# A change to a kernel

A Trainium2 kernel in raw Bass. Each change is traced through the code before it is run; then its result is given, and at the end why.

## The inputs

From the reference program:

~~~python
D_MODEL = 1024
BATCH = 1
SEQ = 256
DEPTH = 2
MIX_A = 512
SGU_GROUPS = 4
SGU_DG = MIX_A // SGU_GROUPS
CHUNK = 128
N_Q_HEADS = 8
N_KV_HEADS = 2
HEAD_DIM = 64
GQ = N_Q_HEADS // N_KV_HEADS
MIX_B = N_Q_HEADS * HEAD_DIM
MIX_WIDTH = MIX_A + MIX_B
WINDOW = 128
BLOCK = 128
N_BUCKETS = 32
MAX_DISTANCE = 128
D_FF = 2816
IN_COLS = 2 * MIX_A + MIX_B + 2 * N_KV_HEADS * HEAD_DIM
EPS = 1e-6
NEG_INF = -1e30
kernel_name = "hybrid_sgu_swa_macaron_encoder"
_drawn_inputs = setup_inputs
def setup_inputs(seed: int = 0) -> dict:
    key = jax.random.key(seed)
    ks = jax.random.split(key, 20)
    f = jnp.float32
    nrm = lambda k, shape, scale: jax.random.normal(k, shape, f) * scale
    gain = lambda k, shape: 1.0 + 0.05 * jax.random.normal(k, shape, f)
    return {
        "x": jax.random.normal(ks[0], (BATCH, SEQ, D_MODEL), f),
        "ffn1_norm": gain(ks[1], (DEPTH, D_MODEL)),
        "ffn1_w_in": nrm(ks[2], (DEPTH, D_MODEL, 2 * D_FF), D_MODEL ** -0.5),
        "ffn1_w_out": nrm(ks[3], (DEPTH, D_FF, D_MODEL), D_FF ** -0.5),
        "mix_norm": gain(ks[4], (DEPTH, D_MODEL)),
        "w_mix_in": nrm(ks[5], (DEPTH, D_MODEL, IN_COLS), D_MODEL ** -0.5),
        "sgu_norm": gain(ks[6], (DEPTH, MIX_A)),
        "sgu_w": nrm(ks[7], (DEPTH, SGU_GROUPS, CHUNK, CHUNK), 0.5 * CHUNK ** -0.5),
        "sgu_b": gain(ks[8], (DEPTH, SGU_GROUPS, CHUNK)),
        "q_norm": gain(ks[9], (DEPTH, HEAD_DIM)),
        "k_norm": gain(ks[10], (DEPTH, HEAD_DIM)),
        "sink": nrm(ks[11], (DEPTH, N_Q_HEADS), 0.5),
        "rel_bias": nrm(ks[12], (N_BUCKETS, N_Q_HEADS), 0.5),
        "w_mix_out": nrm(ks[13], (DEPTH, MIX_WIDTH, D_MODEL), MIX_WIDTH ** -0.5),
        "ffn2_norm": gain(ks[14], (DEPTH, D_MODEL)),
        "ffn2_w_in": nrm(ks[15], (DEPTH, D_MODEL, 2 * D_FF), D_MODEL ** -0.5),
        "ffn2_w_out": nrm(ks[16], (DEPTH, D_FF, D_MODEL), D_FF ** -0.5),
    }
def setup_inputs(seed=0):
    import zlib
    import numpy as np
    out = dict(_drawn_inputs(seed))
    spreads = {}
    factors = {'sgu_norm': 3.929, 'q_norm': 8.0, 'k_norm': 8.0, 'sink': 8.0}
    for name, (base, spread) in spreads.items():
        noise = np.random.default_rng([zlib.crc32(name.encode()), seed]).standard_normal(out[name].shape)
        drawn = base * np.exp(spread * noise) if base else spread * noise
        out[name] = __import__('jax').numpy.asarray(drawn.astype(out[name].dtype))
    for name, factor in factors.items():
        out[name] = (out[name] * factor).astype(out[name].dtype)
    return out
~~~

## The kernel

This version passes the check below. Parts that the changes do not touch are left out, as marked.

~~~python
from contextlib import ExitStack
import numpy as np
import concourse.bass as bass
from concourse import mybir
F32 = mybir.dt.float32
F32R = mybir.dt.float32r
BF16 = mybir.dt.bfloat16
ACT = mybir.ActivationFunctionType
ALU = mybir.AluOpType
AX_X = mybir.AxisListType.X
P = 128
EPS = 1e-6
NEG_INF = -1e30
WINDOW = 128
N_BUCKETS = 32
MAX_DISTANCE = 128
SLOTS = 6
RAW = 3
UNIT = 2048
FC = 256
LAYER_POS = 78
EMPTY = 44
BIAS_AFTER = 6
LAYER_UNITS = LAYER_POS - 1
FFN_BASE = (0, 45)
POS_KV, POS_Q, POS_V, POS_U, POS_OUT = 33, 34, 36, 38, 40
OUT_TILES = (4, 6, 0, 2)
RAW_UNITS = tuple(len([p for p in range(LAYER_POS) if p % RAW == r and p != EMPTY]) for r in range(RAW))
def nth(p):
    return p if p < EMPTY else p - 1
def pos_in(f, c, u):
    return FFN_BASE[f] + (u if c == 0 else 3 * c - 1 + u)
def pos_out(f, c):
    return FFN_BASE[f] + (3 * c + 4 if c < 10 else 32)
def bucket_of(rel):
    nb = N_BUCKETS // 2
    n = np.abs(rel)
    exact = nb // 2
    large = exact + (np.log(np.maximum(n, 1).astype(np.float32) / exact)
                     / np.log(MAX_DISTANCE / exact) * (nb - exact)).astype(np.int32)
    return (rel > 0).astype(np.int32) * nb + np.where(n < exact, n, np.minimum(large, nb - 1))
def runs_of_buckets():
    rel = np.arange(-WINDOW, WINDOW + 1)
    b = bucket_of(rel)
    cuts = [0] + [i for i in range(1, len(b)) if b[i] != b[i - 1]] + [len(b)]
    return [(int(rel[a]), int(rel[z - 1]) + 1, int(b[a])) for a, z in zip(cuts, cuts[1:])]
FILLS = ["ws", "k0", "q0", "k1", "q1", "p0a", "p0b", "p1a", "p1b", "p2a", "p2b", "o0", "p3a", "p3b", "a0", "o1", "a1"]
BY_ACT = [n for n in FILLS if not n.endswith("b")]
BY_DVE = [n for n in FILLS if n.endswith("b") or n[0] in "kqoa"]
PROJ = ["KV", "Q", "V", "U"]
TAKEN = ["KV0", "Q0", "KV1", "Q1", "V0", "V1", "U0", "U1"]
NORMED = ["K0", "Q0", "K1", "Q1", "V0", "V1"]
def encoder(nc, x, ffn1_norm, ffn1_w_in, ffn1_w_out, mix_norm, w_mix_in, sgu_norm, sgu_w, sgu_b,
            q_norm, k_norm, sink, rel_bias, w_mix_out, ffn2_norm, ffn2_w_in, ffn2_w_out, out):
    _, S, D = x.shape
    DEPTH = ffn1_w_in.shape[0]
    DFF = ffn1_w_out.shape[1]
    NCH = DFF // FC
    MIX_A = sgu_norm.shape[1]
    NG = sgu_w.shape[1]
    HD = q_norm.shape[1]
    NH = sink.shape[1]
    KT = D // P
# ... lines 64 to 70 left out
    RELS = 2 * S - 1
    bias_rows = nc.dram_tensor("bias_rows", (NH, P, RELS), F32, kind="Internal").ap()
    with ExitStack() as ctx:
        def sb(name, shape, dt=F32):
            return ctx.enter_context(nc.sbuf_tensor(name, shape, dt))
        def bank(name):
            return ctx.enter_context(nc.psum_tensor(name, [P, 512], F32))
        def sem(name):
            return ctx.enter_context(nc.semaphore(name))
        raw = sb("raw", [P, RAW, UNIT])
        w_hi = sb("w_hi", [P, SLOTS, UNIT], F32R)
        w_lo = sb("w_lo", [P, SLOTS, UNIT], F32R)
        xs = sb("xs", [P, 2, D])
        xT_hi = sb("xT_hi", [P, KT, S], F32R)
        xT_lo = sb("xT_lo", [P, KT, S], F32R)
        hT_hi = sb("hT_hi", [P, 2, 2, S], F32R)
        hT_lo = sb("hT_lo", [P, 2, 2, S], F32R)
# ... lines 88 to 107 left out
        ident = sb("ident", [P, P])
        NROW = 60
# ... lines 110 to 112 left out
        G_Q, G_K, G_B = 3 * KT, 3 * KT + 1, 3 * KT + 2
# ... lines 114 to 128 left out
        U = [bank("U0"), bank("U1")]
        acc = [[bank("C0"), bank("C1")], [bank("D0"), bank("D1")]]
        C0, C1 = acc[0]
        TR = [bank("TR0"), bank("TR1")]
        PROJ_BANK = {"KV0": U[0], "KV1": U[1], "Q0": C0, "Q1": C1, "V0": U[0], "V1": U[1],
                     "U0": acc[1][0], "U1": U[0]}
        PV, SG = acc[1][1], U[1]
# ... lines 136 to 150 left out
        lo_ready = sem("lo_ready")
        units_used = sem("units_used")
        gu_ready = sem("gu_ready")
        silu_done = sem("silu_done")
        h_done = sem("h_done")
        hT_psum = sem("hT_psum")
        hT_hi_done = sem("hT_hi_done")
        hT_lo_done = sem("hT_lo_done")
        acc_ready = sem("acc_ready")
        half_sum = sem("half_sum")
        x_new = sem("x_new")
# ... lines 162 to 164 left out
        xT_lo_done = sem("xT_lo_done")
# ... lines 166 to 189 left out
        def n_unit(L, p, j=0):
            return L * LAYER_UNITS + j * 6 + (nth(p) + 1)
        def n_used(L, p, j=0):
            return L * LAYER_UNITS + j * 6 + (SLOTS + nth(p) + 1)
        def n_slot_free(L, p, j=0):
            if p < SLOTS:
                return L * LAYER_UNITS + (p + 1)
            return n_used(L, p - SLOTS if p - SLOTS != EMPTY else p - 2 * SLOTS, j)
        def n_raw_free(L, p, j=0):
            if p < RAW:
                return L * LAYER_UNITS + (p + 1)
            q = p - RAW if p - RAW != EMPTY else p - 2 * RAW
            return L * LAYER_UNITS + j * 6 + (RAW + nth(q) + 1)
        def n_loaded(L, p, j=0):
            k = p // RAW - (1 if p > EMPTY and p % RAW == EMPTY % RAW else 0)
            return L * (32 * RAW_UNITS[p % RAW]) + j * 64 + 32 * (k + 1)
        def n_ffn(L, f, c, t, j=0):
            return L * (4 * NCH) + j * 4 + (2 * NCH * f + 2 * c + t + 1)
        def n_gu(L, f, c, j=0):
            return L * (2 * NCH) + j * 2 + (NCH * f + c + 1)
        def n_tran(L, q, t, half):
            return L * 12 + (4 * q + 2 * t + half + 1)
        def n_x_new(L, ph, t, half):
            return L * 12 + (4 * (ph + 1) + 2 * t + half + 1)
        def n_inv(L, q, t):
            return L * 6 + (2 * q + t + 1)
        def n_of(L, names, name):
            return L * len(names) + (names.index(name) + 1)
        block = ctx.enter_context(nc.Block())
        @block.sync
        def _(sp):
            def load(L, p, parts, j=0):
                sp.wait_ge(lo_ready, n_raw_free(L, p, j))
                sp.sem_inc(turns_sp, 1)
                dst = raw[:, p % RAW, :]
                for d, s in parts(dst):
                    sp.dma_start(d, s).then_inc(unit_loaded[p % RAW], 16)
            def load_in(L, f, c, u, j=0):
                def parts(dst):
                    d = dst.rearrange("p (k g n) -> p k g n", k=4, g=2)
                    for g in range(2):
                        cols = bass.ds(j * (2 * FC) + (g * DFF + c * FC), FC)
                        yield d[:, :, g, :], w_in[f][bass.ds(L, 1), :, 4 * u:4 * u + 4, cols][0]
                load(L, pos_in(f, c, u), parts, j)
            def load_out(L, f, c, j=0):
                def parts(dst):
                    for kk in range(2):
                        yield (dst[:, kk * D:(kk + 1) * D],
                               w_out[f][bass.ds(L, 1), :, bass.ds(j * 4 + (2 * c + kk), 1), :][0, :, 0, :])
                load(L, pos_out(f, c), parts, j)
            def load_mix(L, p, col, width, k0):
                def parts(dst):
                    n = UNIT // width // 2
                    d = dst.rearrange("p (k n) -> p k n", n=width)
                    for i in range(2):
                        yield (d[:, i * n:(i + 1) * n, :],
                               mix_in[bass.ds(L, 1), :, k0 + i * n:k0 + (i + 1) * n, col:col + width][0])
                load(L, p, parts)
            def load_mix_out(L, i):
                def parts(dst):
                    for kk in range(2):
                        yield dst[:, kk * D:(kk + 1) * D], mix_out[bass.ds(L, 1), :, OUT_TILES[i] + kk, :][0]
                load(L, POS_OUT + i, parts)
            def ffn_weights(L, f):
                def chunk(c, j=0):
                    load_in(L, f, c + 1, 0, j)
                    load_in(L, f, c + 1, 1, j)
                    load_out(L, f, c, j)
# ... lines 258 to 292 left out
            def step(ins, L=0, count=True):
                nonlocal steps
                steps += 1
                ins.then_inc(pool_step, 1)
                pool.wait_ge(pool_step, L * per_layer + steps)
# ... lines 298 to 312 left out
            def rsqrt(L, dst, src, tmp, n, width):
                pool.sem_inc(turns_pool, 1)
                step(pool.tensor_scalar(tmp, src, 1.0 / n, EPS, ALU.mult, ALU.add), L)
                return pool.tensor_tensor(dst, tmp, mhalf[:, 0:width], ALU.pow)
            def inverse_rms(L, q, t):
                pool.wait_ge(ms_done, n_inv(L, q, t))
                rsqrt(L, inv[:, t:t + 1], ms[:, t:t + 1], mean[:, 30 + t:31 + t], D, 1).then_inc(inv_done, 1)
            def squares(L, name, src, n):
                if name != "K0":
                    pool.wait_ge(sums_done, n_of(L, NORMED, NORMED[NORMED.index(name) - 1]))
                pool.wait_ge(proj_taken, n_of(L, TAKEN, name.replace("K", "KV")))
                pool.tensor_tensor(sq[:, 0:n], src, src, ALU.mult).then_inc(sq_done, 1)
            def norm(L, name, c0, groups, n):
                pool.wait_ge(sums_done, n_of(L, NORMED, name))
                return rsqrt(L, rstd[:, c0:c0 + groups], sums[:, c0:c0 + groups], mean[:, c0:c0 + groups], n, groups)
# ... lines 328 to 366 left out
        def _(act):
            def split(L, p, j=0):
                act.wait_ge(unit_loaded[p % RAW], n_loaded(L, p, j))
                act.wait_ge(units_used, n_slot_free(L, p, j))
                a = 0
                if p < 2:
                    a = UNIT // 2
                    act.activation(w_hi[:, p, 0:a], raw[:, p, 0:a], ACT.Copy).then_inc(half_hi, 1)
                act.activation(w_hi[:, p % SLOTS, a:], raw[:, p % RAW, a:], ACT.Copy).then_inc(hi_ready, 1)
            def silu(L, f, c, t, j=0):
                if t == 0:
                    act.wait_ge(gu_ready, n_gu(L, f, c, j))
                else:
                    act.wait_ge(units_used, n_used(L, pos_in(f, c, 1), j))
                if c == 0:
                    act.wait_ge(inv_done, n_inv(L, 2 * f, t))
                else:
                    act.wait_ge(h_done, n_ffn(L, f, c - 1, t, j))
                act.activation(gate[:, t, :], U[t][:, 0:FC], ACT.Silu, scale=inv[:, t:t + 1]).then_inc(silu_done, 1)
            def take_hT(L, f, c, t, j=0):
                act.wait_ge(hT_psum, n_ffn(L, f, c, t, j))
                act.activation(hT_hi[:, c % 2, :, t * P:(t + 1) * P],
                               TR[t][:, 0:FC].rearrange("p (k n) -> p k n", k=2), ACT.Copy).then_inc(hT_hi_done, 1)
            def sum_squares(L, ph, t):
                if ph < 0:
                    act.wait_ge(x_loaded[t], 16)
                else:
                    act.wait_ge(x_new, n_x_new(L, ph, t, 1))
                if ph >= 0 or t == 1:
                    act.wait_ge(ms_done, n_inv(L, ph + 1, t) - 1)
                act.activation(sq[:, :].bitcast(BF16), xs[:, t, :], ACT.Square, accum_out=ms[:, t:t + 1]).then_inc(ms_done, 1)
            def take_xT(L, q, t):
                for half in range(2):
                    act.wait_ge(xg_done, n_tran(L, q, t, half))
                    act.activation(xT_hi[:, 4 * half:4 * half + 4, t * P:(t + 1) * P],
                                   xg[:, half, :].rearrange("p (k n) -> p k n", k=4), ACT.Copy).then_inc(xT_hi_done, 1)
            def ffn(L, f, after):
                def chunk(c, j=0):
                    if c > 0:
                        silu(L, f, c - 1, 1, j)
                    split(L, pos_in(f, c + 1, 0), j)
                    if c > 0:
                        take_hT(L, f, c - 1, 0, j)
                        take_hT(L, f, c - 1, 1, j)
                    silu(L, f, c, 0, j)
                    split(L, pos_in(f, c + 1, 1), j)
                    split(L, pos_out(f, c), j)
                chunk(0)
                with act.Fori(0, 4) as j:
                    chunk(1, j)
                    chunk(2, j)
                chunk(9)
                silu(L, f, 9, 1)
                split(L, pos_out(f, 10))
                take_hT(L, f, 9, 0)
                take_hT(L, f, 9, 1)
                silu(L, f, 10, 0)
                if after is not None:
                    split(L, after[0])
                silu(L, f, 10, 1)
                take_hT(L, f, 10, 0)
                if after is None:
                    with act.If(L < DEPTH - 1):
                        split(L + 1, 0)
                        split(L + 1, 1)
                else:
                    split(L, after[1])
                take_hT(L, f, 10, 1)
                sum_squares(L, 2 * f, 0)
                if after is None:
                    with act.If(L < DEPTH - 1):
                        take_xT(L, 3, 0)
                else:
                    take_xT(L, 1, 0)
                    split(L, after[2])
                sum_squares(L, 2 * f, 1)
            def take(L, name, dst, func, width):
                t = int(name[-1])
                if t == 0:
                    act.wait_ge(proj_ready, n_of(L, PROJ, name[:-1]))
                else:
                    last = {"KV": POS_KV, "Q": POS_Q + 1, "V": POS_V + 1, "U": POS_U + 1}[name[:-1]]
                    act.wait_ge(units_used, n_used(L, last))
                if name[:-1] == "KV":
                    act.wait_ge(inv_done, n_inv(L, 1, t))
                act.activation(dst, PROJ_BANK[name][:, 0:width], func, scale=inv[:, t:t + 1]).then_inc(proj_taken, 1)
            def evacuate(L, name, dst, width=512, scale=1.0):
                n = FILLS.index(name)
                act.wait_ge(tr_filled, n_of(L, FILLS, name))
                src = TR[n % 2][:, 0:width]
                if len(dst.shape) == 3:
                    src = src.rearrange("p (k n) -> p k n", k=dst.shape[1])
                act.activation(dst, src, ACT.Copy, scale=scale).then_inc(tr_act, 1)
            def exps(L, r):
                t, half = divmod(r, 2)
                act.wait_ge(scores_biased, L * 4 + (r + 1))
                for i in range(4):
                    c = t * NH + 4 * half + i
                    act.activation(sc[:, r % 2, i, :], sc[:, r % 2, i, :], ACT.Exp, bias=nmx[:, c:c + 1],
                                   accum_out=den[:, c:c + 1])
                c = t * NH + 4 * half
                act.activation(esink[:, c:c + 4], sd[:, c:c + 4], ACT.Exp).then_inc(probs_ready, 1)
# ... lines 469 to 523 left out
        def _(dve):
            steps = 0
            per_layer = 0
            def step(ins, L=0):
                nonlocal steps
                steps += 1
                ins.then_inc(dve_step, 1)
                dve.wait_ge(dve_step, L * per_layer + steps)
            def split(L, p, j=0):
                a = 0
                if p < 2:
                    a = UNIT // 2
                    dve.wait_ge(half_hi, L * 2 + (p + 1))
                    dve.tensor_tensor(w_lo[:, p, 0:a], raw[:, p, 0:a], w_hi[:, p, 0:a].bitcast(F32),
                                      ALU.subtract).then_inc(half_lo, 1)
                dve.wait_ge(hi_ready, n_unit(L, p, j))
                dve.tensor_tensor(w_lo[:, p % SLOTS, a:], raw[:, p % RAW, a:], w_hi[:, p % SLOTS, a:].bitcast(F32),
                                  ALU.subtract).then_inc(lo_ready, 1)
            def mul(L, f, c, t, j=0):
                dve.wait_ge(silu_done, n_ffn(L, f, c, t, j))
                dve.scalar_tensor_tensor(out=h[:, t, :], in0=U[t][:, FC:2 * FC], scalar=inv[:, t:t + 1],
                                         in1=gate[:, t, :], op0=ALU.mult, op1=ALU.mult).then_inc(h_done, 1)
            def take_hT(L, f, c, t, j=0):
                dve.wait_ge(hT_hi_done, n_ffn(L, f, c, t, j))
                cols = slice(t * P, (t + 1) * P)
                dve.tensor_tensor(hT_lo[:, c % 2, :, cols], TR[t][:, 0:FC].rearrange("p (k n) -> p k n", k=2),
                                  hT_hi[:, c % 2, :, cols].bitcast(F32), ALU.subtract).then_inc(hT_lo_done, 1)
            def residual(L, ph, t):
                if t == 0:
                    dve.wait_ge(acc_ready, L * 3 + (ph + 1))
                elif ph == 1:
                    dve.wait_ge(units_used, n_used(L, POS_OUT + 3))
                else:
                    dve.wait_ge(half_sum, L * 2 + (ph // 2 + 1))
                for half in range(2):
                    if t == 1 and half == 1 and ph != 1:
                        dve.wait_ge(units_used, n_used(L, pos_out(ph // 2, 10)))
                        dve.sem_inc(turns_dve, 1)
                    xh = xs[:, t, half * 512:(half + 1) * 512]
                    dve.scalar_tensor_tensor(out=xh, in0=acc[t][half][:, :], scalar=1.0 if ph == 1 else 0.5, in1=xh,
                                             op0=ALU.mult, op1=ALU.add).then_inc(x_new, 1)
            def take_xT(L, q, t):
                g0 = {0: 2 * KT, 1: 0, 2: KT, 3: 2 * KT}[q]
                for half in range(2):
                    dve.wait_ge(xT_psum, n_tran(L, q, t, half))
                    gain = gcur[:, g0 + 4 * half:g0 + 4 * half + 4].unsqueeze(2).to_broadcast([P, 4, P])
                    dve.tensor_tensor(xg[:, half, :].rearrange("p (k n) -> p k n", k=4),
                                      TR[half][:, :].rearrange("p (k n) -> p k n", k=4), gain, ALU.mult).then_inc(xg_done, 1)
                for half in range(2):
                    dve.wait_ge(xT_hi_done, n_tran(L, q, t, half))
                    ks, cols = slice(4 * half, 4 * half + 4), slice(t * P, (t + 1) * P)
                    dve.tensor_tensor(xT_lo[:, ks, cols], xg[:, half, :].rearrange("p (k n) -> p k n", k=4),
                                      xT_hi[:, ks, cols].bitcast(F32), ALU.subtract).then_inc(xT_lo_done, 1)
            def layer_gains(L):
                for c, src in ((0, 2 * KT), (KT, 4 * KT), (2 * KT, KT)):
                    dve.tensor_copy(gcur[:, c:c + KT], gall[:, bass.ds(L * KT + src, KT)])
                dve.tensor_scalar(gcur[:, G_Q:G_Q + 1], gall[:, bass.ds(L + 48, 1)], float(HD) ** -0.5, None, ALU.mult)
                dve.tensor_copy(gcur[:, G_K:G_K + 1], gall[:, bass.ds(L + 50, 1)])
                step(dve.tensor_copy(gcur[:, G_B:G_B + NG], gall[:, bass.ds(L * NG + 52, NG)]), L)
            def ffn(L, f, after):
                def chunk(c, j=0):
                    if c > 0:
                        mul(L, f, c - 1, 1, j)
                    split(L, pos_in(f, c + 1, 0), j)
                    if c > 0:
                        take_hT(L, f, c - 1, 0, j)
                        take_hT(L, f, c - 1, 1, j)
                    else:
                        dve.wait_ge(inv_done, n_inv(L, 2 * f, 1))
                    mul(L, f, c, 0, j)
                    split(L, pos_in(f, c + 1, 1), j)
                    split(L, pos_out(f, c), j)
                chunk(0)
                with dve.Fori(0, 4) as j:
                    chunk(1, j)
                    chunk(2, j)
                if f == 0:
                    layer_gains(L)
                chunk(9)
                mul(L, f, 9, 1)
                split(L, pos_out(f, 10))
                take_hT(L, f, 9, 0)
                take_hT(L, f, 9, 1)
                mul(L, f, 10, 0)
                if after is not None:
                    split(L, after[0])
                mul(L, f, 10, 1)
                take_hT(L, f, 10, 0)
                if after is None:
                    with dve.If(L < DEPTH - 1):
                        split(L + 1, 0)
                        split(L + 1, 1)
                else:
                    split(L, after[1])
                take_hT(L, f, 10, 1)
                residual(L, 2 * f, 0)
                if after is None:
                    with dve.If(L < DEPTH - 1):
                        take_xT(L, 3, 0)
                else:
                    take_xT(L, 1, 0)
                residual(L, 2 * f, 1)
                if after is not None:
                    split(L, after[2])
            def sum_of(L, name, c0, groups, n):
                dve.wait_ge(sq_done, n_of(L, NORMED, name))
                dve.tensor_reduce(sums[:, c0:c0 + groups], sq[:, 0:groups * n].rearrange("p (g n) -> p g n", g=groups),
                                  AX_X, ALU.add).then_inc(sums_done, 1)
            def scale_k(L, t):
                dve.wait_ge(rstd_done, L * 2 + (t + 1))
                for g in range(2):
                    last = dve.tensor_scalar(kd[:, t, g, :].rearrange("p (a d) -> p a d", a=2),
                                             kv[:, t, g * HD:(g + 1) * HD].unsqueeze(1).to_broadcast([P, 2, HD]),
                                             rstd[:, 2 * t + g:2 * t + g + 1], None, ALU.mult)
                last.then_inc(k_normed, 1)
# ... lines 639 to 654 left out
            def evacuate(L, name, dst, src_hi=None):
                n = FILLS.index(name)
                if src_hi is None:
                    dve.wait_ge(tr_filled, n_of(L, FILLS, name))
                    dve.tensor_copy(dst, TR[n % 2][:, :]).then_inc(tr_dve, 1)
                else:
                    dve.wait_ge(tr_act, n_of(L, BY_ACT, name))
                    dve.tensor_tensor(dst, TR[n % 2][:, :].rearrange("p (k n) -> p k n", k=4), src_hi.bitcast(F32),
                                      ALU.subtract).then_inc(tr_dve, 1)
            def evacuate_lo(L, name, dst, hi, gain):
                n = FILLS.index(name)
                dve.wait_ge(tr_act, n_of(L, BY_ACT, name))
                dve.scalar_tensor_tensor(out=dst, in0=TR[n % 2][:, 0:dst.shape[1] * P].rearrange("p (k n) -> p k n", n=P),
                                         scalar=gain, in1=hi.bitcast(F32), op0=ALU.mult, op1=ALU.subtract
                                         ).then_inc(tr_dve, 1)
# ... lines 670 to 678 left out
            def gated(L, t):
                dve.wait_ge(sg_ready, L * 2 + (t + 1))
                dve.wait_ge(proj_taken, n_of(L, TAKEN, f"U{t}"))
                for g in range(NG):
                    cols = slice(g * P, (g + 1) * P)
                    last = dve.scalar_tensor_tensor(out=qs[:, t, cols], in0=SG[:, cols], scalar=gcur[:, G_B + g:G_B + g + 1],
                                                    in1=qs[:, t, cols], op0=ALU.add, op1=ALU.mult)
                last.then_inc(a_done, 1)
# ... lines 687 to 751 left out
        def _(pe):
            def split_ready(L, p, j=0):
                pe.wait_ge(lo_ready, L * LAYER_UNITS + j * 6 + (RAW + nth(p) + 1))
            def products(outs, x_hi, x_lo, slot, cols, start, stop):
                for out_, c in zip(outs, cols):
                    pe.matmul(out_, x_hi, w_hi[:, slot, c], start=start, stop=False)
                    pe.matmul(out_, x_hi, w_lo[:, slot, c], start=False, stop=False)
                for out_, c in zip(outs, cols):
                    last = pe.matmul(out_, x_lo, w_hi[:, slot, c], start=False, stop=stop)
                return last
            def project(L, p, t, u, dst, width, j=0):
                if p < 2:
                    pe.wait_ge(half_lo, L * 2 + (p + 1))
                else:
                    split_ready(L, p, j)
                n = UNIT // width
                for kk in range(n):
                    if p < 2 and kk == n // 2:
                        split_ready(L, p, j)
                    k = n * u + kk
                    last = products([dst], xT_hi[:, k, t * P:(t + 1) * P], xT_lo[:, k, t * P:(t + 1) * P], p % SLOTS,
                                    [slice(kk * width, (kk + 1) * width)], k == 0, k == KT - 1)
                if t == 1:
                    last.then_inc(units_used, 1)
                return last
            def sum_out(L, p, t, lhs_hi, lhs_lo, start, stop, j=0):
                split_ready(L, p, j)
                for kk in range(2):
                    last = products([acc[t][0][:, :], acc[t][1][:, :]], lhs_hi(kk), lhs_lo(kk), p % SLOTS,
                                    [slice(kk * D + n * 512, kk * D + (n + 1) * 512) for n in range(2)],
                                    start and kk == 0, stop and kk == 1)
                if t == 1:
                    last.then_inc(units_used, 1)
                return last
            def transpose_x(L, q, t):
                for half in range(2):
                    for i in range(4):
                        k = 4 * half + i
                        last = pe.transpose(TR[half][:, i * P:(i + 1) * P], xs[:, t, k * P:(k + 1) * P], ident[:, :])
                    last.then_inc(xT_psum, 1)
            def ffn(L, f):
                def enter(c, t, u, j=0):
                    if c == 0 and u == 0:
                        pe.wait_ge(xT_lo_done, n_tran(L, 2 * f, t, 1))
                    if c > 0 and u == 0:
                        pe.wait_ge(h_done, n_ffn(L, f, c - 1, t, j))
                    last = project(L, pos_in(f, c, u), t, u, U[t][:, :], 2 * FC, j)
                    if t == 0 and u == 1:
                        last.then_inc(gu_ready, 1)
                def transpose_h(c, t, j=0):
                    pe.wait_ge(h_done, n_ffn(L, f, c, t, j))
                    for kk in range(2):
                        last = pe.transpose(TR[t][:, kk * P:(kk + 1) * P], h[:, t, kk * P:(kk + 1) * P], ident[:, :])
                    last.then_inc(hT_psum, 1)
                def leave(c, t, j=0):
                    pe.wait_ge(hT_lo_done, n_ffn(L, f, c, t, j))
                    cols = slice(t * P, (t + 1) * P)
                    last = sum_out(L, pos_out(f, c), t, lambda kk: hT_hi[:, c % 2, kk, cols],
                                   lambda kk: hT_lo[:, c % 2, kk, cols], c == 0, c == NCH - 1, j)
                    if t == 0 and c == NCH - 1:
                        last.then_inc(acc_ready, 1)
                enter(0, 0, 0)
                if f == 1:
                    pe.wait_ge(x_new, n_x_new(L, 1, 1, 1))
                else:
                    pe.wait_ge(x_loaded[1], 16)
                    pe.wait_ge(x_new, n_x_new(L, -1, 1, 1))
                pe.wait_ge(xg_done, n_tran(L, 2 * f, 0, 1))
                transpose_x(L, 2 * f, 1)
                enter(0, 0, 1)
                enter(0, 1, 0)
                enter(0, 1, 1)
                def chunk(c, j=0):
                    enter(c, 0, 0, j)
                    enter(c, 0, 1, j)
                    transpose_h(c - 1, 0, j)
                    transpose_h(c - 1, 1, j)
                    enter(c, 1, 0, j)
                    enter(c, 1, 1, j)
                    leave(c - 1, 0, j)
                    leave(c - 1, 1, j)
                chunk(1)
                with pe.Fori(0, 3) as j:
                    chunk(2, j)
                    chunk(3, j)
                chunk(8)
                chunk(9)
                enter(10, 0, 0)
                enter(10, 0, 1)
                transpose_h(9, 0)
                transpose_h(9, 1)
                enter(10, 1, 0)
                enter(10, 1, 1)
                transpose_h(10, 0)
                leave(9, 0)
                leave(10, 0)
                transpose_h(10, 1)
                leave(9, 1)
                pe.wait_ge(x_new, n_x_new(L, 2 * f, 0, 1))
                pe.wait_ge(hT_lo_done, n_ffn(L, f, 10, 1))
                if f == 1:
                    with pe.If(L < DEPTH - 1):
                        transpose_x(L, 3, 0)
                else:
                    transpose_x(L, 1, 0)
                split_ready(L, pos_out(f, 10))
                for n in range(2):
                    for kk in range(2):
                        last = products([acc[1][n][:, :]], hT_hi[:, 0, kk, P:2 * P], hT_lo[:, 0, kk, P:2 * P],
                                        pos_out(f, 10) % SLOTS, [slice(kk * D + n * 512, kk * D + (n + 1) * 512)],
                                        False, kk == 1)
                    last.then_inc(half_sum if n == 0 else units_used, 1)
            def fill(L, name, blocks):
                n = FILLS.index(name)
                if n >= 2:
                    before = FILLS[n - 2]
                    if before in BY_DVE:
                        pe.wait_ge(tr_dve, n_of(L, BY_DVE, before))
                    else:
                        pe.wait_ge(tr_act, n_of(L, BY_ACT, before))
                else:
                    pe.wait_ge(xg_done, n_tran(L, 1, 1, n))
                for i, b in enumerate(blocks):
                    last = pe.transpose(TR[n % 2][:, i * P:(i + 1) * P], b, ident[:, :])
                last.then_inc(tr_filled, 1)
# ... lines 877 to 888 left out
            def probs_T(L, r):
                pe.wait_ge(probs_ready, L * 4 + (r + 1))
                for part in range(2):
                    fill(L, f"p{r}{'ab'[part]}", [sc[:, r % 2, 2 * part + i, b * P:(b + 1) * P]
                                                  for i in range(2) for b in range(2)])
# ... lines 894 to 904 left out
            def spatial(L, t):
                pe.wait_ge(v_normed, L * 2 + (t + 1))
                for g in range(NG):
                    cols = slice(g * P, (g + 1) * P)
                    last = pe.matmul(SG[:, cols], wsT[:, cols], gv[:, t, cols], start=True, stop=True)
                last.then_inc(sg_ready, 1)
            def tiles(v, t):
                return [v[:, t, i * P:(i + 1) * P] for i in range(4)]
            def mix_out_of(L, i, t):
                cols = slice(t * P, (t + 1) * P)
                return sum_out(L, POS_OUT + i, t, lambda kk: xT_hi[:, OUT_TILES[i] + kk, cols],
                               lambda kk: xT_lo[:, OUT_TILES[i] + kk, cols], i == 0, i == 3)
            def warm_up(n):
                for _ in range(n):
                    pe.matmul(C1[:, 0:P], ident[:, :], ident[:, :], start=True, stop=True)
# ... lines 920 to 1005 left out
_INS = ["x", "ffn1_norm", "ffn1_w_in", "ffn1_w_out", "mix_norm", "w_mix_in", "sgu_norm", "sgu_w", "sgu_b",
        "q_norm", "k_norm", "sink", "rel_bias", "w_mix_out", "ffn2_norm", "ffn2_w_in", "ffn2_w_out"]
def kernel(**inputs):
# ... lines 1009 to 1014 left out
    for name in _INS:
        a = _np.ascontiguousarray(inputs[name])
        arrays[f"in_{name}_dram"] = a
        args.append(nc.dram_tensor(f"in_{name}_dram", a.shape, _mybir.dt.from_np(a.dtype), kind="ExternalInput").ap())
    args.append(nc.dram_tensor("out_0_dram", arrays["in_x_dram"].shape, _mybir.dt.float32, kind="ExternalOutput").ap())
# ... lines 1020 to 1023 left out
~~~

## The check

Each version is built for the chip and then run in the instruction-level simulator with its race detector on. The run must end, and the outputs must be finite and agree with the reference within bounds. A version can fail by a data race, a semaphore race, a deadlock, NaN or inf, wrong values, a read of memory that it has not written, or a refusal by the build. The simulator fills memory that was never written with NaN and refuses most reads of bytes that still belong to an earlier tile. The race detector takes semaphore waits and drains, with what follows from them, as order. Queue order serves between TensorE's matmuls and transposes, except in the row-tile case below; on another engine it does not order a compute instruction's write after an earlier compute instruction's read, whatever the distance. It also counts as data races, when nothing orders them, two engines on one PSUM bank and 32-partition quadrant, reads included; two matmuls from different row tiles of one tiling mode into one bank and quadrant; and two Pool instructions in which different Q7 cores both read or both write the same 16 partitions, the cores being counted from each operand's start partition. A wait on an engine's compute instruction covers its earlier compute instructions. Most reads of SBUF or PSUM bytes last written under another tensor's name are refused, padding included.

## Change 1, to the kernel above

~~~diff
--- before.py
+++ after.py
@@ -151,6 +151,7 @@
         lo_ready = sem("lo_ready")
         units_used = sem("units_used")
         gu_ready = sem("gu_ready")
+        half_rows_in = sem("half_rows_in")
         silu_done = sem("silu_done")
         h_done = sem("h_done")
         hT_psum = sem("hT_psum")
@@ -205,8 +206,10 @@
             return L * (32 * RAW_UNITS[p % RAW]) + j * 64 + 32 * (k + 1)
         def n_ffn(L, f, c, t, j=0):
             return L * (4 * NCH) + j * 4 + (2 * NCH * f + 2 * c + t + 1)
-        def n_gu(L, f, c, j=0):
-            return L * (2 * NCH) + j * 2 + (NCH * f + c + 1)
+        def n_gu(L, f, c):
+            return L * 4 + (2 * f + c + 1)
+        def n_turn(L, f, c, leaving, j=0):
+            return L * (4 * (NCH - 2)) + j * 4 + (2 * (NCH - 2) * f + 2 * (c - 2) + leaving + 1)
         def n_tran(L, q, t, half):
             return L * 12 + (4 * q + 2 * t + half + 1)
         def n_x_new(L, ph, t, half):
@@ -215,6 +218,13 @@
             return L * 6 + (2 * q + t + 1)
         def n_of(L, names, name):
             return L * len(names) + (names.index(name) + 1)
+        def h_view(hT, c, i):
+            if c in (0, NCH - 1):
+                return hT[:, c % 2, :, i * P:(i + 1) * P]
+            return hT[:, c % 2, :, :].rearrange("p k m -> p (k m)").rearrange(
+                "p (b i n) -> p b i n", b=4, i=2)[:, :, i, :]
+        def tr_view(c, i):
+            return TR[i][:, 0:FC].rearrange("p (b n) -> p b n", b=2 if c in (0, NCH - 1) else 4)
         block = ctx.enter_context(nc.Block())
         @block.sync
         def _(sp):
@@ -374,8 +384,8 @@
                     act.activation(w_hi[:, p, 0:a], raw[:, p, 0:a], ACT.Copy).then_inc(half_hi, 1)
                 act.activation(w_hi[:, p % SLOTS, a:], raw[:, p % RAW, a:], ACT.Copy).then_inc(hi_ready, 1)
             def silu(L, f, c, t, j=0):
-                if t == 0:
-                    act.wait_ge(gu_ready, n_gu(L, f, c, j))
+                if c < 2 and t == 0:
+                    act.wait_ge(gu_ready, n_gu(L, f, c))
                 else:
                     act.wait_ge(units_used, n_used(L, pos_in(f, c, 1), j))
                 if c == 0:
@@ -383,10 +393,9 @@
                 else:
                     act.wait_ge(h_done, n_ffn(L, f, c - 1, t, j))
                 act.activation(gate[:, t, :], U[t][:, 0:FC], ACT.Silu, scale=inv[:, t:t + 1]).then_inc(silu_done, 1)
-            def take_hT(L, f, c, t, j=0):
-                act.wait_ge(hT_psum, n_ffn(L, f, c, t, j))
-                act.activation(hT_hi[:, c % 2, :, t * P:(t + 1) * P],
-                               TR[t][:, 0:FC].rearrange("p (k n) -> p k n", k=2), ACT.Copy).then_inc(hT_hi_done, 1)
+            def take_hT(L, f, c, i, j=0):
+                act.wait_ge(hT_psum, n_ffn(L, f, c, i, j))
+                act.activation(h_view(hT_hi, c, i), tr_view(c, i), ACT.Copy).then_inc(hT_hi_done, 1)
             def sum_squares(L, ph, t):
                 if ph < 0:
                     act.wait_ge(x_loaded[t], 16)
@@ -401,37 +410,49 @@
                     act.activation(xT_hi[:, 4 * half:4 * half + 4, t * P:(t + 1) * P],
                                    xg[:, half, :].rearrange("p (k n) -> p k n", k=4), ACT.Copy).then_inc(xT_hi_done, 1)
             def ffn(L, f, after):
+                def by_tile(c):
+                    if c > 0:
+                        silu(L, f, c - 1, 1)
+                    split(L, pos_in(f, c + 1, 0))
+                    if c > 0:
+                        take_hT(L, f, c - 1, 0)
+                        take_hT(L, f, c - 1, 1)
+                    silu(L, f, c, 0)
+                    split(L, pos_in(f, c + 1, 1))
+                    split(L, pos_out(f, c))
                 def chunk(c, j=0):
-                    if c > 0:
-                        silu(L, f, c - 1, 1, j)
+                    if c > 2:
+                        silu(L, f, c - 1, 0, j)
+                    silu(L, f, c - 1, 1, j)
                     split(L, pos_in(f, c + 1, 0), j)
-                    if c > 0:
-                        take_hT(L, f, c - 1, 0, j)
-                        take_hT(L, f, c - 1, 1, j)
-                    silu(L, f, c, 0, j)
                     split(L, pos_in(f, c + 1, 1), j)
+                    take_hT(L, f, c - 1, 0, j)
+                    take_hT(L, f, c - 1, 1, j)
                     split(L, pos_out(f, c), j)
-                chunk(0)
-                with act.Fori(0, 4) as j:
-                    chunk(1, j)
-                    chunk(2, j)
+                by_tile(0)
+                by_tile(1)
+                chunk(2)
+                with act.Fori(0, 3) as j:
+                    chunk(3, j)
+                    chunk(4, j)
                 chunk(9)
+                silu(L, f, 9, 0)
                 silu(L, f, 9, 1)
                 split(L, pos_out(f, 10))
                 take_hT(L, f, 9, 0)
                 take_hT(L, f, 9, 1)
-                silu(L, f, 10, 0)
-                if after is not None:
-                    split(L, after[0])
-                silu(L, f, 10, 1)
-                take_hT(L, f, 10, 0)
                 if after is None:
                     with act.If(L < DEPTH - 1):
                         split(L + 1, 0)
                         split(L + 1, 1)
                 else:
+                    split(L, after[0])
+                silu(L, f, 10, 0)
+                silu(L, f, 10, 1)
+                take_hT(L, f, 10, 0)
+                take_hT(L, f, 10, 1)
+                if after is not None:
                     split(L, after[1])
-                take_hT(L, f, 10, 1)
                 sum_squares(L, 2 * f, 0)
                 if after is None:
                     with act.If(L < DEPTH - 1):
@@ -543,11 +564,10 @@
                 dve.wait_ge(silu_done, n_ffn(L, f, c, t, j))
                 dve.scalar_tensor_tensor(out=h[:, t, :], in0=U[t][:, FC:2 * FC], scalar=inv[:, t:t + 1],
                                          in1=gate[:, t, :], op0=ALU.mult, op1=ALU.mult).then_inc(h_done, 1)
-            def take_hT(L, f, c, t, j=0):
-                dve.wait_ge(hT_hi_done, n_ffn(L, f, c, t, j))
-                cols = slice(t * P, (t + 1) * P)
-                dve.tensor_tensor(hT_lo[:, c % 2, :, cols], TR[t][:, 0:FC].rearrange("p (k n) -> p k n", k=2),
-                                  hT_hi[:, c % 2, :, cols].bitcast(F32), ALU.subtract).then_inc(hT_lo_done, 1)
+            def take_hT(L, f, c, i, j=0):
+                dve.wait_ge(hT_hi_done, n_ffn(L, f, c, i, j))
+                dve.tensor_tensor(h_view(hT_lo, c, i), tr_view(c, i), h_view(hT_hi, c, i).bitcast(F32),
+                                  ALU.subtract).then_inc(hT_lo_done, 1)
             def residual(L, ph, t):
                 if t == 0:
                     dve.wait_ge(acc_ready, L * 3 + (ph + 1))
@@ -581,41 +601,53 @@
                 dve.tensor_copy(gcur[:, G_K:G_K + 1], gall[:, bass.ds(L + 50, 1)])
                 step(dve.tensor_copy(gcur[:, G_B:G_B + NG], gall[:, bass.ds(L * NG + 52, NG)]), L)
             def ffn(L, f, after):
-                def chunk(c, j=0):
+                def by_tile(c):
                     if c > 0:
-                        mul(L, f, c - 1, 1, j)
-                    split(L, pos_in(f, c + 1, 0), j)
+                        mul(L, f, c - 1, 1)
+                    split(L, pos_in(f, c + 1, 0))
                     if c > 0:
-                        take_hT(L, f, c - 1, 0, j)
-                        take_hT(L, f, c - 1, 1, j)
+                        take_hT(L, f, c - 1, 0)
+                        take_hT(L, f, c - 1, 1)
                     else:
                         dve.wait_ge(inv_done, n_inv(L, 2 * f, 1))
-                    mul(L, f, c, 0, j)
+                    mul(L, f, c, 0)
+                    split(L, pos_in(f, c + 1, 1))
+                    split(L, pos_out(f, c))
+                def chunk(c, j=0):
+                    if c > 2:
+                        mul(L, f, c - 1, 0, j)
+                    mul(L, f, c - 1, 1, j)
+                    split(L, pos_in(f, c + 1, 0), j)
+                    take_hT(L, f, c - 1, 0, j)
+                    take_hT(L, f, c - 1, 1, j)
                     split(L, pos_in(f, c + 1, 1), j)
                     split(L, pos_out(f, c), j)
-                chunk(0)
-                with dve.Fori(0, 4) as j:
-                    chunk(1, j)
-                    chunk(2, j)
+                by_tile(0)
+                by_tile(1)
+                chunk(2)
+                with dve.Fori(0, 3) as j:
+                    chunk(3, j)
+                    chunk(4, j)
                 if f == 0:
                     layer_gains(L)
                 chunk(9)
+                mul(L, f, 9, 0)
                 mul(L, f, 9, 1)
                 split(L, pos_out(f, 10))
                 take_hT(L, f, 9, 0)
                 take_hT(L, f, 9, 1)
-                mul(L, f, 10, 0)
-                if after is not None:
-                    split(L, after[0])
-                mul(L, f, 10, 1)
-                take_hT(L, f, 10, 0)
                 if after is None:
                     with dve.If(L < DEPTH - 1):
                         split(L + 1, 0)
                         split(L + 1, 1)
                 else:
+                    split(L, after[0])
+                mul(L, f, 10, 0)
+                mul(L, f, 10, 1)
+                take_hT(L, f, 10, 0)
+                take_hT(L, f, 10, 1)
+                if after is not None:
                     split(L, after[1])
-                take_hT(L, f, 10, 1)
                 residual(L, 2 * f, 0)
                 if after is None:
                     with dve.If(L < DEPTH - 1):
@@ -783,6 +815,9 @@
                 if t == 1:
                     last.then_inc(units_used, 1)
                 return last
+            HP = P // 2
+            ROWS = (slice(0, HP), slice(HP, P))
+            PRODUCTS = ((0, 0), (0, 1), (1, 0))
             def transpose_x(L, q, t):
                 for half in range(2):
                     for i in range(4):
@@ -790,26 +825,79 @@
                         last = pe.transpose(TR[half][:, i * P:(i + 1) * P], xs[:, t, k * P:(k + 1) * P], ident[:, :])
                     last.then_inc(xT_psum, 1)
             def ffn(L, f):
-                def enter(c, t, u, j=0):
-                    if c == 0 and u == 0:
-                        pe.wait_ge(xT_lo_done, n_tran(L, 2 * f, t, 1))
-                    if c > 0 and u == 0:
-                        pe.wait_ge(h_done, n_ffn(L, f, c - 1, t, j))
-                    last = project(L, pos_in(f, c, u), t, u, U[t][:, :], 2 * FC, j)
+                def enter(c, t, u):
+                    if c == 0:
+                        pe.wait_ge(xT_lo_done, n_tran(L, 2 * f, t, u))
+                    elif u == 0:
+                        pe.wait_ge(h_done, n_ffn(L, f, c - 1, t))
+                    last = project(L, pos_in(f, c, u), t, u, U[t][:, :], 2 * FC)
                     if t == 0 and u == 1:
                         last.then_inc(gu_ready, 1)
-                def transpose_h(c, t, j=0):
-                    pe.wait_ge(h_done, n_ffn(L, f, c, t, j))
+                def enter_pair(c, u, swap, j=0):
+                    p = pos_in(f, c, u)
+                    if not swap:
+                        if u == 0:
+                            pe.wait_ge(h_done, n_ffn(L, f, c - 1, 1, j))
+                        split_ready(L, p, j)
+                    elif u == 0:
+                        pe.wait_ge(half_rows_in, n_turn(L, f, c, 0, j))
+                    for kk in range(4):
+                        k, cols = 4 * u + kk, slice(kk * 2 * FC, (kk + 1) * 2 * FC)
+                        for lo_x, lo_w in PRODUCTS:
+                            x_, w_ = (xT_lo if lo_x else xT_hi), (w_lo if lo_w else w_hi)
+                            for i in range(2):
+                                t = 1 - i if swap else i
+                                last = pe.matmul(U[t][:, :], x_[ROWS[i], k, t * P:(t + 1) * P], w_[ROWS[i], p % SLOTS, cols],
+                                                 start=not swap and k == 0 and not lo_x and not lo_w,
+                                                 stop=swap and k == KT - 1 and lo_x == 1)
+                    if swap:
+                        last.then_inc(units_used, 1)
+                    elif u == 1:
+                        last.then_inc(half_rows_in, 1)
+                def leave_pair(c, kks, swap, j=0):
+                    p = pos_out(f, c)
+                    if swap:
+                        pe.wait_ge(half_rows_in, n_turn(L, f, c + 1, 1, j))
+                    else:
+                        pe.wait_ge(hT_lo_done, n_ffn(L, f, c, 1, j))
+                        split_ready(L, p, j)
+                    for n in range(2):
+                        for kk in kks:
+                            for lo_h, lo_w in PRODUCTS:
+                                h_, w_ = (hT_lo if lo_h else hT_hi), (w_lo if lo_w else w_hi)
+                                for i in range(2):
+                                    t = 1 - i if swap else i
+                                    last = pe.matmul(acc[t][n][:, :], h_[ROWS[i], c % 2, kk, t * P:(t + 1) * P],
+                                                     w_[ROWS[i], p % SLOTS, kk * D + n * 512:kk * D + (n + 1) * 512],
+                                                     start=False, stop=False)
+                    if not swap:
+                        last.then_inc(half_rows_in, 1)
+                    return last
+                def transpose_h(c, t):
+                    pe.wait_ge(h_done, n_ffn(L, f, c, t))
                     for kk in range(2):
                         last = pe.transpose(TR[t][:, kk * P:(kk + 1) * P], h[:, t, kk * P:(kk + 1) * P], ident[:, :])
                     last.then_inc(hT_psum, 1)
-                def leave(c, t, j=0):
-                    pe.wait_ge(hT_lo_done, n_ffn(L, f, c, t, j))
-                    cols = slice(t * P, (t + 1) * P)
-                    last = sum_out(L, pos_out(f, c), t, lambda kk: hT_hi[:, c % 2, kk, cols],
-                                   lambda kk: hT_lo[:, c % 2, kk, cols], c == 0, c == NCH - 1, j)
-                    if t == 0 and c == NCH - 1:
-                        last.then_inc(acc_ready, 1)
+                def transpose_h_pair():
+                    for b in range(4):
+                        kk, t = divmod(b, 2)
+                        for i in range(2):
+                            last = pe.transpose(TR[i][:, b * HP:(b + 1) * HP], h[ROWS[i], t, kk * P:(kk + 1) * P],
+                                                ident[ROWS[i], ROWS[i]])
+                            if b == 3:
+                                last.then_inc(hT_psum, 1)
+                def leave(c, t, kks=(0, 1)):
+                    pe.wait_ge(hT_lo_done, n_ffn(L, f, c, t))
+                    p = pos_out(f, c)
+                    split_ready(L, p)
+                    for kk in kks:
+                        last = products([acc[t][0][:, :], acc[t][1][:, :]], hT_hi[:, c % 2, kk, t * P:(t + 1) * P],
+                                        hT_lo[:, c % 2, kk, t * P:(t + 1) * P], p % SLOTS,
+                                        [slice(kk * D + n * 512, kk * D + (n + 1) * 512) for n in range(2)],
+                                        c == 0 and kk == 0, c == NCH - 1 and kk == 1)
+                    if t == 1:
+                        last.then_inc(units_used, 1)
+                    return last
                 enter(0, 0, 0)
                 if f == 1:
                     pe.wait_ge(x_new, n_x_new(L, 1, 1, 1))
@@ -821,46 +909,54 @@
                 enter(0, 0, 1)
                 enter(0, 1, 0)
                 enter(0, 1, 1)
+                enter(1, 0, 0)
+                enter(1, 0, 1)
+                transpose_h(0, 0)
+                transpose_h(0, 1)
+                enter(1, 1, 0)
+                enter(1, 1, 1)
+                leave(0, 0)
+                leave(0, 1)
                 def chunk(c, j=0):
-                    enter(c, 0, 0, j)
-                    enter(c, 0, 1, j)
-                    transpose_h(c - 1, 0, j)
-                    transpose_h(c - 1, 1, j)
-                    enter(c, 1, 0, j)
-                    enter(c, 1, 1, j)
-                    leave(c - 1, 0, j)
-                    leave(c - 1, 1, j)
-                chunk(1)
+                    enter_pair(c, 0, False, j)
+                    transpose_h_pair()
+                    enter_pair(c, 1, False, j)
+                    leave_pair(c - 1, (0, 1), False, j)
+                    enter_pair(c, 0, True, j)
+                    enter_pair(c, 1, True, j)
+                    leave_pair(c - 1, (0, 1), True, j).then_inc(units_used, 1)
                 with pe.Fori(0, 3) as j:
                     chunk(2, j)
                     chunk(3, j)
                 chunk(8)
                 chunk(9)
-                enter(10, 0, 0)
-                enter(10, 0, 1)
-                transpose_h(9, 0)
-                transpose_h(9, 1)
-                enter(10, 1, 0)
-                enter(10, 1, 1)
+                enter_pair(10, 0, False)
+                transpose_h_pair()
+                enter_pair(10, 1, False)
+                leave_pair(9, (0,), False)
+                enter_pair(10, 0, True)
+                enter_pair(10, 1, True)
+                leave_pair(9, (0,), True)
+                leave(9, 0, (1,))
                 transpose_h(10, 0)
-                leave(9, 0)
-                leave(10, 0)
                 transpose_h(10, 1)
-                leave(9, 1)
-                pe.wait_ge(x_new, n_x_new(L, 2 * f, 0, 1))
+                leave(9, 1, (1,))
+                leave(10, 0).then_inc(acc_ready, 1)
+                split_ready(L, pos_out(f, 10))
                 pe.wait_ge(hT_lo_done, n_ffn(L, f, 10, 1))
-                if f == 1:
-                    with pe.If(L < DEPTH - 1):
-                        transpose_x(L, 3, 0)
-                else:
-                    transpose_x(L, 1, 0)
-                split_ready(L, pos_out(f, 10))
                 for n in range(2):
                     for kk in range(2):
                         last = products([acc[1][n][:, :]], hT_hi[:, 0, kk, P:2 * P], hT_lo[:, 0, kk, P:2 * P],
                                         pos_out(f, 10) % SLOTS, [slice(kk * D + n * 512, kk * D + (n + 1) * 512)],
                                         False, kk == 1)
                     last.then_inc(half_sum if n == 0 else units_used, 1)
+                    if n == 0:
+                        pe.wait_ge(x_new, n_x_new(L, 2 * f, 0, 1))
+                        if f == 1:
+                            with pe.If(L < DEPTH - 1):
+                                transpose_x(L, 3, 0)
+                        else:
+                            transpose_x(L, 1, 0)
             def fill(L, name, blocks):
                 n = FILLS.index(name)
                 if n >= 2:
~~~

### Trace

1. Hunks in order.
   - Semaphores: adds `half_rows_in`.
   - Counters: `n_gu` becomes 2 per FFN; `n_turn` is new, 18 per FFN.
   - Views: `h_view`, `tr_view` over `hT_hi`, `hT_lo`, `TR[i]`.
   - ACT: `silu` waits `units_used` for c ≥ 2; `take_hT` uses the views; `ffn` is `by_tile(0)`, `by_tile(1)`, `chunk(2)`, a 3-trip loop of chunks 3 and 4, `chunk(9)`, then a new tail.
   - DVE: the same restructuring for `take_hT` and `ffn`.
   - PE: `enter` waits per half of xT; `enter_pair`, `leave_pair` and `transpose_h_pair` use 64-row tiles on `U`, `acc`, `TR`; `leave` takes `kks`; `transpose_x` moves between the last two product groups.

2. Values of `n_turn`. NCH = 11, so it is L*36 + 18f + 2(c-2) + leaving + 1 + 4j. Chunk 2 increments `half_rows_in` after the unswapped u = 1 (value 1) and after the unswapped leave (value 2). The swapped enter waits for 1. The swapped `leave_pair(1)` asks for `n_turn(c+1, 1)` = 2. Chunk 3 uses 3 and 4; trip j = 1 starts at 5; chunk 10 uses 17 and 18. FFN 1 starts at 19. Counts agree.

3. Row tiles in one bank. Unswapped, tile 0 writes `U[0]` and tile 1 `U[1]`; swapped, the banks cross. The PSUM page of the Trainium skill says different row tiles in one bank × quadrant raise a collision and software must separate them. Is each crossing waited for?
   - Unswapped to swapped on U: `pe.wait_ge(half_rows_in, n_turn(L, f, c, 0, j))`, met by the last unswapped matmul, and the wait covers earlier ones.
   - Swapped to next unswapped on U: the wait on `h_done(c,1)`, which follows `silu`, which follows `units_used` from the last swapped matmul.
   - acc, unswapped to swapped: the wait for `leaving` = 1.
   - acc, swapped to the next chunk's unswapped: `hT_lo_done(c,1)` follows transposes queued after the swapped leave.
   All four are closed by real waits.

4. Return to full rows in chunk 10. `leave_pair(9,(0,),True)` ends with tile 1 in `acc[0]` and tile 0 in `acc[1]`; then `leave(9, 0, (1,))` writes `acc[0]` with all 128 rows, and its wait on `hT_lo_done(9,0)` is already met. Nothing else separates the two. A 128-row matmul overlaps both tiles' rows and belongs to another tiling mode, whereas the conflict rule names different row tiles of one mode; queue order then serves. This remains a point of residual risk.

5. Arithmetic. `U[0]` receives rows 0–63 of t = 0 unswapped and rows 64–127 swapped; `U[1]` the reverse. `start` is true once per bank, at k = 0 of the first product; swapped matmuls accumulate. Each pass makes hi·hi, hi·lo, lo·hi, as `products` does. acc starts only in `leave(0, t)` at kk = 0. For chunk 9, kk = 0 goes by pairs and kk = 1 by `leave`. Sums are complete.

6. Transposes. Tile i turns `h[ROWS[i], t, kk*P:...]` (64×128) with `ident[ROWS[i], ROWS[i]]`, a true 64×64 identity, into `TR[i]` columns b*64, b = 2kk + t. `h_view` maps flat b*128 + i*64 + n, which is kk*256 + t*128 + i*64 + n, exactly `hT[kk, t*P + i*64 + n]`. Chunks 0 and 10 use whole-tile views on all three engines. Operands start at partition 0 or 64, the same on both sides, with output in one bank. Legal and right.

7. Does `hT_psum` count safely? The b = 3 transposes of tiles 0 and 1 increment it in turn; ACT reads `TR[0]` at the first and `TR[1]` at the second. The TensorE page says matmuls, row-tiled ones included, complete in program order, so the first increment belongs to tile 0.

8. Buffer reuse.
   - TR: transposes of h(c) follow a leave that waited `hT_lo_done(c-1,1)`; the final `transpose_x` follows the wait on `hT_lo_done(10,1)`.
   - h: `mul(1,0)` follows DVE's `take_hT(0,1)`; from c = 2, `silu` waits a `units_used` issued after the transposes of c-1.
   - gate: `silu` waits `h_done(c-1,t)`.
   - hT parity: writing c needs its transposes, queued after the leave of c-2.
   No unguarded overwrite.

9. `units_used` order. PE increments positions 0, 1, 2, 3, 4 (`leave(0,1)`), then chunk 2 gives 5, 6, 7. Chunk 10 gives 29, 30; `leave(9,1,(1,))` gives 31 and the final group 32. That matches `n_used`. `silu(2,0)` in the loop waits position 6 plus 6j; middle trip j = 1 asks for 12, which is `pos_in(4,1)`. `gu_ready` rises at `enter(0,0,1)` and `enter(1,0,1)`, matching L*4 + 2f + c + 1.

10. Could the queues cycle? ACT in chunk c splits 3c+2 and 3c+3, needing 3c-4 and 3c-3 used, both from PE chunk c-1. The split of 3c+4 needs 3c-2, also freed by then. ACT puts both splits before `take_hT`, DVE one; neither needs PE's later half. In the tail, `split(L + 1, 0)` needs `units_used` (L+1)*77 + 1, which is position 72, and the next is 73, both freed in chunk 9. Its raw slots need 75 and 76, split in chunk 9. `silu(10)` then waits position 75, or 30 for f = 0, which PE reaches after `h_done(9,1)` and earlier splits.

11. PE tail. `acc_ready` comes from `leave(10,0)`, allowing `residual(2f,0)` on `acc[0]` while PE writes `acc[1]`. `half_sum` precedes the wait on `x_new(2f,0,1)`, which DVE gives after `take_hT(10,1)` and its splits. `transpose_x` feeds `take_xT`, and `residual` t = 1 waits `half_sum`, then position 32. PE writes `acc[1][1]` while DVE reads `acc[1][0]`, a different bank. No cycle.

12. `enter(0,t,u)` now waits half u. `project` reads k = 4u..4u+3, exactly the columns of that half in `take_xT`. The first `enter` writes `U[0]`: for f = 1, DVE's `gated` already waited `proj_taken` for U1 ahead of this `take_xT`. Closed.

13. Forecast: no certain fault is found. The riskiest new access is the crossed row tiles into `U` and `acc`, closed by the `half_rows_in` waits; the 64-row to 128-row step at `leave(9, 0, (1,))` rests on queue order across modes. A pass is the likelier result, with a data race as the chief alternative.

Verdict before the run: it passes the check (chance of passing: 77 in 100).

### Result

The version passed the check. It also gave the right result on a Trainium2 chip.

## Why change 1 passed

A near version failed with a data race:

~~~text
RaceCondition: Single-core race (core 0)
READ(hT_hi) without proper synchronization with prior op WRITE(hT_hi) which is Activation instruction #90, but this READ is only synchronized with Activation instructions through #89.
Prior Instruction I-1231 : ACT Activation wait:S[hT_psum]>=R[Activation_tmp_1228] out=[dt.float32r@hT_hi_set+128:[[1024, 128], [256, 2], [1, 128]]] in=[dt.float32@TR1_set:[[512, 128], [1, 256]], 0, 1, 0] func=ActivationFunctionType.Copy  update:S[hT_hi_done]++1
[cut]
~~~

From that version to this one:

~~~diff
--- before.py
+++ after.py
@@ -944,4 +944,5 @@
                 leave(10, 0).then_inc(acc_ready, 1)
                 split_ready(L, pos_out(f, 10))
+                pe.wait_ge(hT_lo_done, n_ffn(L, f, 10, 1))
                 for n in range(2):
                     for kk in range(2):
@@ -952,5 +953,4 @@
                     if n == 0:
                         pe.wait_ge(x_new, n_x_new(L, 2 * f, 0, 1))
-                        pe.wait_ge(hT_lo_done, n_ffn(L, f, 10, 1))
                         if f == 1:
                             with pe.If(L < DEPTH - 1):
~~~

The easiest place to break is the FFN tail on PE. The last `products` read `hT_hi[:, 0, kk, P:2 * P]` and `hT_lo[:, 0, kk, P:2 * P]`, which ACT and DVE write in `take_hT(L, f, 10, 1)`. `leave(10, 0)` waits only for tile 0, and `split_ready(L, pos_out(f, 10))` covers only weights. `pe.wait_ge(hT_lo_done, n_ffn(L, f, 10, 1))`, placed before the `n` loop, orders both reads, because DVE's subtract itself waits on `hT_hi_done`.

The near version had that wait inside `if n == 0:`, after the first product group. Its message shows a write from `TR1` to `hT_hi_set+128`, pattern `[256, 2], [1, 128]`: the second tile at parity 0 in the whole-tile view, so chunk 0 or 10. The moved line makes chunk 10 the likely one; instruction #89 is then likely the tile 0 copy that `leave(10, 0)` waited for. The rule comes from the checker as the message applies it: a cross-engine read needs a wait reaching the producing write. The kernel before the change held the same wait ahead of `transpose_x` and these products.

The trace in hindsight. The forecast was right. Steps 3 to 11 carried it, but none closed the decisive read: step 8 uses the wait on `hT_lo_done(10,1)` only to protect TR, and step 11 omits it for the hT operands of the last group. Recounted: `n_turn` 1 to 18 per FFN, positions 72 and 73 for the slots, 75 and 76 for raw. Step 12's "already waited `proj_taken` for U1 ahead of this `take_xT`" rests partly on left-out DVE order. Step 4's doubt over 64-row then 128-row matmuls into one `acc` bank raised no race in the simulator, and the chip run gave the right result.

To carry over. When a matmul tail is reordered and a wait moves with it, list every operand that the wait guarded, not only the bank named beside it, and check that it still precedes the first read of each.
